# A change to a kernel

A Trainium2 kernel in Tile. Each change is traced through the code before it is run; then its result is given, and at the end why.

## The inputs

From the reference program:

~~~python
D_MODEL = 1024
BATCH = 1
SEQ = 512
DEPTH = 2
N_EVEN = (DEPTH + 1) // 2
N_ODD = DEPTH // 2
RMS_EPS = 1e-6
MLA_HEADS = 8
MLA_NOPE = 64
MLA_ROPE = 32
MLA_V = 64
Q_LORA = 384
KV_LORA = 256
ROPE_BASE = 10000.0
Q_BLOCK = 128
MLA_OUT = MLA_HEADS * MLA_V
MLA_COLS = Q_LORA + KV_LORA + MLA_ROPE
RWKV_HEAD = 64
RWKV_DIM = D_MODEL // 2
RWKV_HEADS = RWKV_DIM // RWKV_HEAD
DECAY_LORA = 64
AAA_LORA = 64
GATE_LORA = 128
RWKV_GN_EPS = RWKV_HEAD * 1e-5
RWKV_COLS = 3 * RWKV_DIM + DECAY_LORA + AAA_LORA + GATE_LORA
IN_EVEN = MLA_COLS + RWKV_COLS
MIX_EVEN = MLA_OUT + RWKV_DIM
HG_K = 128
HG_HEADS = D_MODEL // HG_K
HG_V = D_MODEL // HG_HEADS
HG_QK_DIM = HG_HEADS * HG_K
HG_V_DIM = HG_HEADS * HG_V
HG_CHUNK = 32
IN_ODD = 2 * HG_QK_DIM + 2 * HG_V_DIM
FFN_HIDDEN = -(-8 * D_MODEL // (3 * 256)) * 256
kernel_name = 'hybrid_mla_rwkv7_hgrn2_adaln'
_first_inputs = setup_inputs
~~~

The reference program's inputs, by name, type and shape:

~~~text
x: float32 [1, 512, 1024]
c: float32 [1, 1024]
positions: int32 [1, 512]
ada_w: float32 [2, 1024, 6144]
ada_b: float32 [2, 6144]
norm_mix: float32 [2, 1024]
norm_ffn: float32 [2, 1024]
w_in_even: float32 [1, 1024, 2464]
mla_q_norm: float32 [1, 384]
mla_w_uq: float32 [1, 384, 768]
mla_kv_norm: float32 [1, 256]
mla_w_ukv: float32 [1, 256, 1024]
rwkv_mu: float32 [1, 1792]
rwkv_w0: float32 [1, 512]
rwkv_w2: float32 [1, 64, 512]
rwkv_a0: float32 [1, 512]
rwkv_a2: float32 [1, 64, 512]
rwkv_g2: float32 [1, 128, 512]
rwkv_k_k: float32 [1, 512]
rwkv_k_a: float32 [1, 512]
rwkv_r_k: float32 [1, 8, 64]
rwkv_ln_w: float32 [1, 512]
rwkv_ln_b: float32 [1, 512]
w_out_even: float32 [1, 1024, 1024]
w_in_odd: float32 [1, 1024, 4096]
hg_lb_logits: float32 [2, 1024]
hg_out_norm: float32 [1, 128]
w_out_odd: float32 [1, 1024, 1024]
ffn_w_gate: float32 [2, 1024, 2816]
ffn_w_up: float32 [2, 1024, 2816]
ffn_w_down: float32 [2, 2816, 1024]
final_norm: float32 [1024]
~~~

## The kernel

This version passes the check below. Parts that the changes do not touch are left out, as marked.

~~~python
from contextlib import ExitStack
from itertools import cycle
import numpy as np
import concourse.bass as bass
import concourse.tile as tile
from concourse import mybir
F32 = mybir.dt.float32
F32R = mybir.dt.float32r
I32 = mybir.dt.int32
NX = 2
MJ, MK = 2, 1
HEAD_OUT = (1, 2, 2, 3)
ADA_A = [1, 2, 1, 0]
ADA_H = [1, 3, 2, 2, 5, 2, 1, 4]
BF16 = mybir.dt.bfloat16
U8 = mybir.dt.uint8
AF = mybir.ActivationFunctionType
ALU = mybir.AluOpType
AX = mybir.AxisListType
PSUM = bass.MemoryType.PSUM
P = 128
T = 512
D = 1024
KT = 8
NB = 4
HID = 2816
HT = 22
C_DEC = float(np.exp(-0.5))
EPS = 1e-6
SCALE = 96.0 ** -0.5
NEG = -1.0e30
TWO_PI = 6.283185307179586
PI2_A = 6.28125
MAGIC = 12582912.0
def _cut(v, bits):
    m, e = np.frexp(v)
    return float(np.ldexp(np.floor(m * 2.0 ** bits), e - bits))
PI2_B = _cut(TWO_PI - PI2_A, 11)
PI2_C = float(np.float32(TWO_PI - PI2_A - PI2_B))
INV_FREQ = np.array([
    1.0, 0.5623413324356079, 0.3162277638912201, 0.17782793939113617, 0.10000000149011612,
    0.05623412877321243, 0.03162277862429619, 0.017782794311642647, 0.009999999776482582,
    0.005623413249850273, 0.003162277862429619, 0.0017782794311642647, 0.0010000000474974513,
    0.000562341301701963, 0.0003162277862429619, 0.00017782794020604342], np.float32)
class Cols:
    def __init__(self):
        self.at, self.n = {}, 0
    def add(self, name, n):
        self.at[name] = (self.n, n)
        self.n += n
PRM = Cols()
for _n, _k in (("ada_b", 96), ("norm_mix", 16), ("norm_ffn", 16), ("final_norm", 8),
               ("q_norm", 3), ("kv_norm", 2), ("mu", 14), ("w0", 4), ("a0", 4), ("k_k", 4),
               ("k_a", 4), ("r_k", 4), ("ln_b", 4), ("ln_w", 4), ("lb", 16), ("out_norm", 1)):
    PRM.add(_n, _k)
CST = Cols()
for _n, _k in (("ident", 128), ("cent", 128), ("BB", 128), ("B2", 2)):
    CST.add(_n, _k)
MSK = Cols()
for _n, _k in (("rw", 256), ("hg", 80), ("diag", 32)):
    MSK.add(_n, _k)
def _const_arrays():
    c = np.zeros((P, CST.n), np.float32)
    m = np.zeros((P, MSK.n), np.float32)
    i = np.arange(P)
    def put(a, cols, name, v):
        o, n = cols.at[name]
        a[:, o:o + n] = v
    put(c, CST, "ident", np.eye(P))
    causal = np.where(np.arange(T)[None] <= i[:, None] + 3 * P, 0.0, NEG).astype(np.float32)
    put(c, CST, "BB", i[:, None] // 64 == i[None] // 64)
    put(c, CST, "cent", np.eye(P) - (i[:, None] // 64 == i[None] // 64) / 64.0)
    e = (i[:64, None] % 32 == i[None] % 32).astype(np.float32)
    put(c, CST, "B2", np.stack([i < 64, i >= 64], 1))
    s, t = i[:, None] % 64, i[None] % 64
    even = np.where(i[None] < 64, s <= t, s < t)
    odd = np.where(i[None] < 64, s < t, s <= t)
    put(m, MSK, "rw", np.concatenate([even, odd], 1))
    s = i[:, None]
    lv = []
    s, j = s % 32, np.arange(32)
    for b in (1, 2, 4, 8, 16):
        tr = j[(j // b) % 2 == 1][None]
        lv.append((s // b + 1 == tr // b) & ((s // b) % 2 == 0))
    put(m, MSK, "hg", np.concatenate(lv, 1))
    put(m, MSK, "diag", s == j[None])
    return c, m, e, causal
def _build(tc, I, out, dbg=None):
    nc = tc.nc
    with ExitStack() as ctx:
        _body(ctx, tc, nc, I, out, dbg or {})
def _body(ctx, tc, nc, I, out, dbg):
    V, S_, G, TE = nc.vector, nc.scalar, nc.gpsimd, nc.tensor
    cnt = [0]
    def nm(s):
        cnt[0] += 1
        return f"{s}_{cnt[0]}"
    def pools(stack, *specs, space=None):
        def make(bufs, n=T, dt=F32):
            tag = nm("p")
            kw = {"space": space} if space else {}
            pool = stack.enter_context(tc.tile_pool(name=tag, bufs=bufs, **kw))
            return lambda d=None: pool.tile([P, n], d or dt, tag=tag, name=nm("t"))
        return [make(*sp) if isinstance(sp, tuple) else make(sp) for sp in specs]
    cp = ctx.enter_context(tc.tile_pool(name="cp", bufs=1))
    WR, WH, WL = pools(ctx, (2, 1024), (2, 1024, F32R), (2, 1024, F32R))
    tp = ctx.enter_context(tc.tile_pool(name="tp", bufs=8))
    X_, = pools(ctx, 8)
    TB = {1: 4, 2: 4, 4: 8, 8: 6}
    def t_(n, dt=F32, own=""):
        return tp.tile([P, n], dt, tag=f"t{n}{own}", name=nm("t"), bufs=4 if own else TB[n])
    def dump(name, ap):
        if name in dbg:
            nc.sync.dma_start(out=dbg[name], in_=ap)
    def load(pool, name, n, dt=F32):
        t = pool.tile([P, n], dt, name="c_" + name)
        nc.sync.dma_start(out=t, in_=I[name])
        return t
    cond = cp.tile([P, D], F32, name="cond")
    nc.sync.dma_start(out=cond[0:1], in_=I["c"])
    condT = load(cp, "cT", KT)
    cst = cp.tile([P, CST.n], F32, name="cst")
    nc.sync.dma_start(out=cst[:, :P], in_=I["cst"][:, :P])
    xT = [X_() for _ in range(KT)]
    for k in range(KT):
        nc.sync.dma_start(out=xT[k], in_=I["xT"][k])
    prm = load(cp, "prm", PRM.n)
    ones, means = cp.tile([P, 1], F32, name="ones"), cp.tile([P, 2], F32, name="means")
    V.memset(ones, 1.0)
    V.memset(means[:, 0:1], 1.0 / 256)
    V.memset(means[:, 1:2], 1.0 / 384)
    msk = cp.tile([P, MSK.n], U8, name="msk")
    def pr(name, j=0, n=1):
        o, _ = PRM.at[name]
        return prm[:, o + j:o + j + n]
    def cs_(name):
        o, n = CST.at[name]
        return cst[:, o:o + n]
    def mk(name, j=0, n=None):
        o, w = MSK.at[name]
        return msk[:, o + j:o + j + (n or w)]
    ident = cs_("ident")
    blk = lambda b: slice(b * P, (b + 1) * P)
    c4 = lambda t: t.rearrange("p (c t) -> p c t", c=4)
    c8 = lambda t: t.rearrange("p (c t) -> p c t", c=8)
    def split(raw, hi, lo, n=T):
        S_.copy(hi[:, :n], raw[:, :n])
        V.tensor_tensor(out=lo[:, :n], in0=raw[:, :n], in1=hi[:, :n].bitcast(F32), op=ALU.subtract)
    wsets, wnext = [(WR, WH, WL)], [0]
    def wload(ap, n, keep=False):
        wnext[0] += 1
        R, H, L = wsets[wnext[0] % len(wsets)]
        raw = R()
        nc.sync.dma_start(out=raw[:, :n], in_=ap)
        hi, lo = H(), L()
        split(raw, hi, lo, n)
        return (hi, lo, raw) if keep else (hi, lo)
    def mm3(ps, w, offs, xs, first=True, last=True):
        n = len(offs)
        hi, lo = w
        for q, o in enumerate(offs):
            xh, xl = xs[q]
            a, b = hi[:, o:o + P], lo[:, o:o + P]
            TE.matmul(ps, a, xh, start=first and q == 0, stop=False)
            TE.matmul(ps, b, xh, start=False, stop=False)
            TE.matmul(ps, a, xl, start=False, stop=last and q == n - 1)
    OFF = [k * P for k in range(KT)]
    early = []
    def dense(PA, ap, xs):
        w = early.pop(0) if early else wload(ap, len(xs) * P)
        ps = PA()
        mm3(ps, w, OFF[:len(xs)], xs)
        return ps
    def rsqrt(src, n, mul, add, cap=None, own=""):
        v = t_(n, own=own)
        V.tensor_scalar(out=v, in0=src, scalar1=mul, scalar2=add, op0=ALU.mult, op1=ALU.add)
        y = t_(n, I32, own)
        V.tensor_scalar(out=y, in0=v.bitcast(I32), scalar1=-0.5, scalar2=float(0x5F3759DF), op0=ALU.mult, op1=ALU.add)
        y = y.bitcast(F32)
        a = t_(n, own=own)
        V.scalar_tensor_tensor(out=a, in0=y, scalar=-0.5, in1=y, op0=ALU.mult, op1=ALU.mult)
        V.tensor_tensor(out=a, in0=a, in1=v, op=ALU.mult)
        z = t_(n, own=own)
        V.scalar_tensor_tensor(out=z, in0=a, scalar=1.5, in1=y, op0=ALU.add, op1=ALU.mult)
        V.tensor_tensor(out=a, in0=z, in1=z, op=ALU.mult)
        V.tensor_tensor(out=a, in0=a, in1=v, op=ALU.mult)
        V.scalar_tensor_tensor(out=v, in0=a, scalar=-10.0 / 3.0, in1=a, op0=ALU.add, op1=ALU.mult)
        V.tensor_scalar(out=v, in0=v, scalar1=0.375, scalar2=1.875, op0=ALU.mult, op1=ALU.add)
        y = t_(n, own=own)
        V.tensor_tensor(out=y, in0=z, in1=v, op=ALU.mult)
        if cap is not None:
            V.tensor_single_scalar(out=y, in_=y, scalar=cap, op=ALU.min)
        return y
    def transpose4(ps, src):
        for b in range(NB):
            TE.transpose(ps[:, blk(b)], src[:, blk(b)], ident)
    class Stats:
        def __init__(self, n, alloc):
            self.n, self.alloc, self.acc, self.last = n, alloc, None, None
        def close(self):
            V.tensor_tensor(out=self.acc, in0=self.acc, in1=self.last, op=ALU.add)
            self.last = None
        def add(self, x):
            if self.acc is None:
                self.acc = self.last
            elif self.last is not None:
                V.tensor_tensor(out=self.acc, in0=self.acc, in1=self.last, op=ALU.add)
            self.last = self.alloc()
            S_.activation(self.last, x, AF.Square)
        def end(self, PB):
            ps = PB()
            ts = [t for t in (self.acc, self.last) if t is not None]
            for t in ts:
                for b in range(NB):
                    TE.matmul(ps[:, b:b + 1], t[:, blk(b)], ones, start=t is ts[0] and b == 0,
                              stop=t is ts[-1] and b == NB - 1)
            return rsqrt(ps[:, :NB], NB, 1.0 / self.n, EPS)
    def token_bc(y, PB):
        ps = PB()
        for b in range(NB):
            TE.matmul(ps[:, blk(b)], y[:, b:b + 1].to_broadcast([P, P]), ident, start=b == 0, stop=b == NB - 1)
        return ps
    S_.activation(cond[0:1], cond[0:1], AF.Silu)
    S_.activation(condT, condT, AF.Silu)
    half_b = cp.tile([P, 96], F32, name="half_b")
    V.tensor_single_scalar(out=half_b, in_=pr("ada_b", 0, 96), scalar=0.5, op=ALU.mult)
    mods = [cp.tile([P, 48], F32, name=f"mod{l}") for l in range(2)]
    gA = [[cp.tile([P, KT], F32, name=f"gA{l}{s}") for s in range(2)] for l in range(2)]
    def ada(l, j, alloc):
        a = t_(2, own="a")
        n, q = 0, 0
        while n < D:
            w = alloc()
            m = w.shape[1]
            nc.sync.dma_start(out=w, in_=I[f"ada{l}"][j, :, n:n + m])
            V.scalar_tensor_tensor(out=w, in0=w, scalar=1.0, in1=cond[:, n:n + m],
                                   op0=ALU.mult, op1=ALU.mult, accum_out=a[:, q:q + 1])
            n, q = n + m, q + 1
        i = 48 * l + j
        if q == 1:
            scales(l, j, a[:, 0:1], bias=pr("ada_b", i))
        else:
            scales(l, j, a, bias=half_b[:, i:i + 1], accum_out=mods[l][:, j:j + 1])
    def ada_pe(l, j, ap, w, ps):
        nc.sync.dma_start(out=w, in_=ap)
        for k in range(KT):
            TE.matmul(ps, w[:, blk(k)], condT[:, k:k + 1], start=k == 0, stop=k == KT - 1)
        scales(l, j, ps, bias=pr("ada_b", 48 * l + j))
    def scales(l, j, src, **kw):
        mod = mods[l][:, j:j + 1]
        S_.activation(mod if "accum_out" not in kw else src, src, AF.Identity, **kw)
        for s, name, o in ((0, "norm_mix", 8), (1, "norm_ffn", 32)):
            if o <= j < o + 8:
                g = pr(name, 8 * l + j - o)
                S_.activation(gA[l][s][:, j - o:j - o + 1], mod, AF.Identity, scale=g, bias=g)
    def mod_tile(l, s, k, rb, M_, H_):
        sh = 24 * s + k
        u = M_()
        V.scalar_tensor_tensor(out=u, in0=xT[k], scalar=gA[l][s][:, k:k + 1], in1=rb, op0=ALU.mult, op1=ALU.mult)
        b = mods[l][:, sh:sh + 1]
        hi, lo = H_(), H_()
        S_.activation(hi, u, AF.Identity, bias=b)
        V.scalar_tensor_tensor(out=lo, in0=u, scalar=b, in1=hi.bitcast(F32), op0=ALU.add, op1=ALU.subtract)
        return hi, lo
    def norm_h(l, s, y, M_, H_, PB):
        rb = token_bc(y, PB)
        return [mod_tile(l, s, k, rb, M_, H_) for k in range(KT)]
    def residual(ps, k, gate, stats):
        V.scalar_tensor_tensor(out=xT[k], in0=ps, scalar=gate, in1=xT[k], op0=ALU.mult, op1=ALU.add)
        if stats:
            stats.add(xT[k])
    def ahead(l, s, ap, nxt, xg, ps, bp, rb):
        hi, lo, raw = wload(ap, D, keep=True)
        for k in range(KT):
            mm3(ps, (hi, lo), [k * P], [xg[k]], first=k == 0, last=k == KT - 1)
        for k in range(KT):
            TE.matmul(bp[:, 0:1], raw[:, blk(k)], mods[l][:, 24 * s + k:24 * s + k + 1],
                      start=k == 0, stop=k == KT - 1)
        b = t_(1, own="b")
        S_.copy(b, bp[:, 0:1])
        early.extend(wload(n, D) for n in nxt)
        def end():
            w = WR()
            t, rbs = w[:, :T], w[:, T:]
            S_.copy(rbs, rb)
            V.tensor_tensor(out=t, in0=ps, in1=rbs, op=ALU.mult)
            return t, b, rbs
        return end
    def scaled(l, s, k, alloc):
        g = gA[l][s][:, k:k + 1]
        hi, lo = alloc(), alloc()
        S_.activation(hi, xT[k], AF.Copy, scale=g)
        V.scalar_tensor_tensor(out=lo, in0=xT[k], scalar=g, in1=hi.bitcast(F32), op0=ALU.mult, op1=ALU.subtract)
        return hi, lo
    def ffn(l, rb, first, extra=(), nxt=None):
        with ExitStack() as st:
            M_, A_, AD = pools(st, 8, (22, T, F32R), (2, 1024))
            PA = lambda: next(banks)()
            todo = list(extra)
            due = [0.0]
            def more(n):
                due[0] += n
                while todo and due[0] >= 1:
                    due[0] -= 1
                    ada(*todo.pop(0), AD)
            hs = [mod_tile(l, 1, k, rb, M_, H_) for k in range(KT)]
            first = first()
            stats = Stats(D, M_)
            nh = HT // 2
            xg = []
            for half in range(2):
                acts = []
                for j in range(half * nh, half * nh + nh):
                    sg = M_()
                    if j == 0:
                        S_.activation(sg, first[0], AF.Silu, bias=first[1])
                    else:
                        S_.activation(sg, dense(PA, I[f"fg{l}"][j], hs), AF.Silu)
                    V.tensor_tensor(out=sg, in0=dense(PA, I[f"fu{l}"][j], hs), in1=sg, op=ALU.mult)
                    hi, lo = A_(), A_()
                    split(sg, hi, lo)
                    acts.append((hi, lo))
                    more(MJ)
                for k in range(KT):
                    ps = PA()
                    o = half * nh * P
                    mm3(ps, wload(I[f"fd{l}"][k, :, o:o + 6 * P], 6 * P), OFF[:6], acts[:6], last=False)
                    mm3(ps, wload(I[f"fd{l}"][k, :, o + 6 * P:o + nh * P], 5 * P), OFF[:5], acts[6:], first=False)
                    residual(ps, k, mods[l][:, 40 + k:41 + k], half and stats)
                    if half and nxt is not None:
                        xg.append(scaled(l + 1, 0, k, H_))
                    more(MK)
            rb = token_bc(stats.end(PB), PB)
            return rb, ahead(l + 1, 0, nxt[0], nxt[1:], xg, PA(), PB(), rb) if nxt is not None else None
    later = iter(range(16, 40))
    def gates(n, alloc):
        for _ in range(n):
            ada(0, next(later), alloc)
    with ExitStack() as l0:
        AB, RP, M_ = pools(l0, (1, 8 * 1024), 21, 20)
        HR = lambda: M_(F32R)
        lp = l0.enter_context(tc.tile_pool(name="lp", bufs=1))
        yh = [None] * KT
        pairs = [None] * 4
        e_all = lp.tile([P, 32], F32, name="e_all")
        bv = [lp.tile([P, T], F32, name=f"bv{p}") for p in range(4)]
        causal = lp.tile([P, T], BF16, name="causal")
        trig = lp.tile([P, T], F32, name="trig")
        onesr = M_()[0:1, :P]
        V.memset(onesr, 1.0)
        with ExitStack() as st:
            PC, = pools(st, 2, space=PSUM)
            for q in range(2):
                ps, cq = PC(), cond[:, q * T:(q + 1) * T]
                TE.matmul(ps, onesr, cq[0:1], start=True, stop=True)
                (V.tensor_copy if q else S_.copy)(cq, ps)
            n = NB * 16
            w, full = M_(), M_()
            pos, freq = full[:, :NB].bitcast(I32), w[:, 2 * n:2 * n + 16]
            nc.sync.dma_start(out=pos, in_=I["pos"])
            nc.sync.dma_start(out=freq, in_=I["freq"])
            posf = t_(4)
            V.tensor_copy(posf, pos)
            ang, turns = w[:, :n], w[:, n:2 * n]
            V.tensor_tensor(out=ang.rearrange("p (b f) -> p b f", b=NB), in0=posf.unsqueeze(2).to_broadcast([P, NB, 16]),
                            in1=freq.unsqueeze(1).to_broadcast([P, NB, 16]), op=ALU.mult)
            def reduce(turn, consts):
                V.tensor_scalar(out=turns, in0=ang, scalar1=1.0 / turn, scalar2=MAGIC, op0=ALU.mult, op1=ALU.add)
                V.tensor_scalar(out=turns, in0=turns, scalar1=-MAGIC, scalar2=None, op0=ALU.add)
                for c in consts:
                    V.scalar_tensor_tensor(out=ang, in0=turns, scalar=-c, in1=ang, op0=ALU.mult, op1=ALU.add)
            reduce(TWO_PI * 4096.0, [c * 4096.0 for c in (PI2_A, PI2_B, PI2_C)])
            reduce(TWO_PI, (PI2_A, PI2_B, PI2_C))
            small = ang.rearrange("p (b f) -> p b f", b=NB)
            ang, turns = full[:, :4 * n], full[:, 4 * n:]
            big = ang.rearrange("p (b s f) -> p b s f", b=NB, s=4)
            V.tensor_scalar(out=big[:, :, 0:2], in0=small.unsqueeze(2).to_broadcast([P, NB, 2, 16]),
                            scalar1=float(np.float32(np.pi / 2)), scalar2=None, op0=ALU.add)
            V.tensor_scalar(out=big[:, :, 2], in0=small, scalar1=-1.0, scalar2=None, op0=ALU.mult)
            V.tensor_copy(big[:, :, 3], small)
            reduce(TWO_PI, (TWO_PI,))
            V.tensor_scalar(out=ang, in0=ang, scalar1=3.1415925, scalar2=-3.1415925, op0=ALU.min, op1=ALU.max)
            sin = M_()
            S_.activation(sin.rearrange("p (b w s) -> p b w s", b=NB, w=2),
                          ang.rearrange("p (b s) -> p b s", b=NB).unsqueeze(2).to_broadcast([P, NB, 2, 64]), AF.Sin)
            ps = PC()
            transpose4(ps, sin)
            S_.copy(trig, ps)
            dump("trig", trig)
        A_all = AB()
        A5 = A_all.rearrange("p (e g w q f) -> p e g w q f", e=2, g=4, w=2, q=4)
        A4 = [A5[:, :, c // 2, c % 2] for c in range(8)]
        chunk = lambda t, c: t[c // 4][:, (c // 2 % 2) * 256 + (c % 2) * P:(c // 2 % 2) * 256 + (c % 2) * P + P]
        SCA, = pools(l0, (1, 1024))
        with ExitStack() as ph:
            RT, = pools(ph, 9)
            pp = ph.enter_context(tc.tile_pool(name="pp", bufs=1))
            omu = pp.tile([P, 14], F32, name="omu")
            V.tensor_scalar(out=omu, in0=pr("mu", 0, 14), scalar1=-1.0, scalar2=1.0, op0=ALU.mult, op1=ALU.add)
            oka = pp.tile([P, 4], F32, name="oka")
            V.tensor_scalar(out=oka, in0=pr("k_a", 0, 4), scalar1=-1.0, scalar2=1.0, op0=ALU.mult, op1=ALU.add)
            rst = pp.tile([P, T], F32, name="rst")
            G.memset(rst, 1.0)
            G.memset(c8(rst)[:, :, 0:1], 0.0)
            def shifted(j, ps, alloc):
                o = alloc()
                S_.activation(o, ps, AF.Copy, scale=omu[:, j:j + 1])
                V.scalar_tensor_tensor(out=o[:, 1:], in0=ps[:, :T - 1], scalar=pr("mu", j), in1=o[:, 1:],
                                       op0=ALU.mult, op1=ALU.add)
                return o
            hs = []
            with ExitStack() as st:
                PA, PP = pools(st, 6, 2, space=PSUM)
                ss, cols = PP(), PP()
                for k in range(KT):
                    sq = M_()
                    S_.activation(sq, xT[k], AF.Square)
                    for b in range(NB):
                        TE.matmul(ss[:, b:b + 1], sq[:, blk(b)], ones, start=k == 0 and b == 0,
                                  stop=k == KT - 1 and b == NB - 1)
                rb = token_bc(rsqrt(ss[:, :NB], NB, 1.0 / D, EPS), PP)
                ps6 = [PA() for _ in range(6)]
                for k in range(KT):
                    for j in (8 + k, k):
                        if k < 2:
                            i = 2 * k + (j < 8)
                            ada_pe(0, j, I["ada0p"][i], A_all[:, 1024 * i:1024 * i + 1024], cols[:, i:i + 1])
                        else:
                            ada(0, j, RP)
                    hs.append(mod_tile(0, 0, k, rb, M_, HR))
                    w = wload(I["win0a"][k], 768)
                    for j in range(6):
                        mm3(ps6[j], w, [j * P], [hs[k]], first=k == 0, last=k == KT - 1)
                pre = {j: shifted(j, ps6[j], RT if j == 0 else RP if j in (1, 4) else X_) for j in (5, 4, 0, 2, 3, 1)}
            G.memset(A_all, 0.0)
            PS, PT, PO = pools(l0, 2, 1, 1, space=PSUM)
            PP, PA1, PA2 = pools(ph, 1, 1, 2, space=PSUM)
            banks = cycle((PA2, PA2, PA1))
            PA = lambda: next(banks)()
            nc.sync.dma_start(out=cst[:, P:], in_=I["cst"][:, P:])
            g2 = load(lp, "g2", T)
            w = RT()
            nc.sync.dma_start(out=w, in_=I["causal"])
            V.tensor_copy(causal, w)
            w2a2 = load(pp, "w2a2", T)
            for o in range(0, MSK.n, T):
                n = min(T, MSK.n - o)
                w = RT()
                nc.sync.dma_start(out=w[:, :n], in_=I["msk"][:, o:o + n])
                V.tensor_copy(msk[:, o:o + n], w[:, :n])
            def rw_prep(p, d, wa):
                k, r, v = d["k"], d["r"], d["v"]
                zw = PT()
                TE.matmul(zw, w2a2[0:64, blk(p)], wa[0:64], start=True, stop=True)
                sw = RT()
                S_.activation(sw, zw, AF.Sigmoid, bias=pr("w0", p))
                za = PO()
                TE.matmul(za, w2a2[64:128, blk(p)], wa[64:128], start=True, stop=True)
                a = RT()
                S_.activation(a, za, AF.Sigmoid, bias=pr("a0", p))
                cs = RT()
                S_.activation(cs, k, AF.Square, scale=pr("k_k", p))
                ss = PP()
                for b in range(NB):
                    TE.matmul(ss[:, 2 * b:2 * b + 2], cs[:, blk(b)], cs_("B2"), start=b == 0, stop=b == NB - 1)
                ri = rsqrt(ss[:, :8], 8, 1.0, 0.0, cap=1e12)
                V.tensor_copy(c8(cs), ri.unsqueeze(2).to_broadcast([P, 8, 64]))
                yield
                rb = PP()
                transpose4(rb, cs)
                kk = RT()
                V.scalar_tensor_tensor(out=kk, in0=k, scalar=pr("k_k", p), in1=rb, op0=ALU.mult, op1=ALU.mult)
                pi = RT()
                V.tensor_tensor_scan(pi, rst, sw, 0.0, ALU.mult, ALU.add)
                mid = t_(8)
                V.tensor_copy(mid.unsqueeze(2), c8(pi)[:, :, 31:32])
                V.tensor_tensor(out=c8(pi), in0=c8(pi), in1=mid.unsqueeze(2).to_broadcast([P, 8, 64]),
                                op=ALU.subtract)
                pw = sw
                S_.activation(pw, pi, AF.Exp, scale=-C_DEC)
                S_.activation(pi, pi, AF.Exp, scale=C_DEC)
                pm, pn = t_(8), t_(8)
                S_.activation(pm, mid, AF.Exp, scale=C_DEC)
                S_.activation(pn, mid, AF.Exp, scale=-C_DEC)
                V.tensor_tensor(out=e_all[:, 8 * p:8 * p + 7].unsqueeze(2), in0=c8(pw)[:, 0:7, 63:64],
                                in1=pn[:, 1:8].unsqueeze(2), op=ALU.mult)
                k2 = cs
                S_.activation(k2, a, AF.Identity, scale=pr("k_a", p), bias=oka[:, p:p + 1])
                V.tensor_tensor(out=k2, in0=k2, in1=k, op=ALU.mult)
                rk = k
                V.scalar_tensor_tensor(out=rk, in0=r, scalar=pr("r_k", p), in1=k2, op0=ALU.mult, op1=ALU.mult)
                yield
                bp = PP()
                TE.matmul(bp, cs_("BB"), rk, start=True, stop=True)
                V.tensor_tensor(out=bv[p], in0=bp, in1=v, op=ALU.mult)
                S_.activation(bv[p], bv[p], AF.Identity, bias=pr("ln_b", p))
                ar, bk = [RP(), RP()], [RP(), RP()]
                g2v = lambda t, q: t[:, 256 * q:256 * q + 256].rearrange("p (g t) -> p g t", g=2)
                g4v = lambda t, q: t[:, 256 * q:256 * q + 256].rearrange("p (g w t) -> p g w t", g=2, w=2)
                inner = lambda t: t.rearrange("p (g x) -> p g x", g=2)[:, :, 64:192]
                inner4 = lambda t: t.rearrange("p (g w t) -> p g w t", g=2, w=4)[:, :, 1:3, :]
                outer = lambda t: t.rearrange("p (g w t) -> p g w t", g=2, w=4)[:, :, 0:4:3, :]
                for q in range(2):
                    V.tensor_tensor(out=inner(ar[q])[:, :, 1:], in0=g2v(kk, q)[:, :, 1:],
                                    in1=g2v(pw, q)[:, :, :P - 1], op=ALU.mult)
                    V.tensor_tensor(out=inner4(ar[q])[:, :, :, 0:1], in0=g4v(kk, q)[:, :, :, 0:1],
                                    in1=pm[:, 4 * q:4 * q + 4].rearrange("p (g w) -> p g w", g=2).unsqueeze(3),
                                    op=ALU.mult)
                    V.tensor_tensor(out=outer(ar[q]), in0=g4v(r, q), in1=g4v(pw, q), op=ALU.mult)
                V.scalar_tensor_tensor(out=kk, in0=kk, scalar=-1.0, in1=a, op0=ALU.mult, op1=ALU.mult)
                for q in range(2):
                    V.tensor_tensor(out=inner(bk[q]), in0=g2v(kk, q), in1=g2v(pi, q), op=ALU.mult)
                    V.tensor_tensor(out=outer(bk[q]), in0=g4v(k2, q), in1=g4v(pi, q), op=ALU.mult)
                pairs[p] = dict(ar=ar, bk=bk, v=v)
            sc = SCA()
            sc5 = sc.rearrange("p (j g h) -> p g h j", j=32, g=4)
            def a_mats(p):
                for hp in range(2):
                    rows = slice(64 * hp, 64 * hp + 64)
                    for w in range(2):
                        ps = (PT, PO)[w]()
                        for g in range(4):
                            c = 2 * g + w
                            TE.matmul(ps[:, blk(g)], chunk(pairs[p]["bk"], c)[rows], chunk(pairs[p]["ar"], c)[rows],
                                      start=g == 0, stop=g == 3)
                        dst = A5[:, hp, :, w, p]
                        V.copy_predicated(dst, mk("rw", P * w, P).unsqueeze(1).to_broadcast([P, 4, P]), c4(ps))
                        o = 64 - 64 * w
                        for b in range(2):
                            rr = slice(o + 32 * b, o + 32 * b + 32)
                            S_.copy(sc5[rr, :, 4 * hp + p], dst[rr, :, o + 32 * b:o + 32 * b + 32])
            proj = lambda j, alloc: pre[j] if j < 6 else shifted(j, dense(PA, I["win0"][j - 6], hs), alloc)
            wa = proj(0, RT)
            S_.activation(wa[0:64], wa[0:64], AF.Tanh)
            todo = iter(())
            for p in range(4):
                d = {}
                d["k"] = proj(2 + 3 * p, X_)
                next(todo, None)
                d["r"] = proj(3 + 3 * p, X_)
                for _ in todo:
                    pass
                if p:
                    a_mats(p - 1)
                d["v"] = proj(4 + 3 * p, RP)
                if p == 0:
                    sg = proj(1, RP)
                    S_.activation(sg, sg, AF.Sigmoid)
                todo = rw_prep(p, d, wa)
                next(todo)
                gates(ADA_A[p], RP)
            for _ in todo:
                pass
            a_mats(3)
        with ExitStack() as ph:
            RM, = pools(ph, 4)
            Rm = []
            with ExitStack() as st:
                SC, GS = pools(st, (2, 1024), (2, 256))
                tmp_, = pools(st, (2, 1024))
                PG, = pools(st, 2, space=PSUM)
# ... lines 562 to 565 left out
                def at(t, row, col, *dims):
                    return bass.AP(tensor=t.tensor, offset=t.offset + 32 * row + col,
                                   ap=[list(t.ap[0])] + [list(d) for d in dims])
# ... lines 569 to 620 left out
            with ExitStack() as st:
                XS, YS, YN, UV, BN, SN = pools(st, 1, 2, 1, 3, 2, (2, 256))
                PX, PU, PT_ = pools(st, 2, 1, 1, space=PSUM)
# ... lines 624 to 629 left out
                def natural(g):
                    ps = PT_()
                    for p in range(4):
                        TE.matmul(ps[:, blk(p)], pairs[p]["v"][:, blk(g)], cs_("cent"), start=p == 0, stop=p == 3)
                    ev, od = UV(), UV()
                    S_.copy(ev[0:64], ps[0:64])
                    S_.copy(od[64:128], ps[64:128])
                    G.memset(ev[64:128], 0.0)
                    G.memset(od[0:64], 0.0)
                    return ev, od
# ... lines 640 to 680 left out
                def finish(c, uv, xy, yo, ys):
                    yrow = slice(yo, yo + 64)
                    for h in range(8):
                        TE.matmul(xy[yrow, h64(h)], A4[c][:, h % 2, h // 2, yrow], uv[:, h64(h)],
                                  start=c == 0 and h == 0, stop=h == 7, tile_position=(0, yo))
                    S_.copy(ys[yrow], xy[yrow])
                def group_norm(g, ys):
# ... lines 688 to 697 left out
                    for p in range(4):
                        V.scalar_tensor_tensor(out=yf[:, blk(p)], in0=ps[:, blk(p)], scalar=pr("ln_w", p),
                                               in1=bv[p][:, blk(g)], op0=ALU.mult, op1=ALU.add)
                    ps = PT_()
# ... lines 702 to 709 left out
                def keys(c):
                    ps = PT_()
                    for p in range(4):
                        TE.transpose(ps[:, blk(p)], chunk(pairs[p]["bk"], c), ident)
                    bn = BN()
                    S_.copy(bn, ps)
                    return bn
# ... lines 717 to 735 left out
        for j in range(5):
            ps = dense(PS, I["winl"][j], hs)
            gain = pr("kv_norm", j) if j < 2 else pr("q_norm", j - 2)
            hi, lo = (HR(), HR()) if j < 2 else (X_(F32R), X_(F32R))
            S_.activation(hi, ps, AF.Copy, scale=gain)
# ... lines 741 to 749 left out
        ps = dense(PS, I["winl"][5], hs)
        kr = M_()
        S_.copy(kr[0:64], ps[0:64])
        rkq = lp.tile([P, 12], F32, name="rkq")
        rs = rsqrt(sums[:, :8], 8, 1.0, EPS, own="l")
        V.tensor_copy(rkq[:, :8], rs)
        V.tensor_single_scalar(out=rkq[:, 8:12], in_=rs[:, 4:8], scalar=-SCALE, op=ALU.mult)
        V.tensor_tensor(out=kr[0:64], in0=kr[0:64], in1=trig[0:64], op=ALU.mult)
        kr4, em = PS(), M_()
        nc.sync.dma_start(out=em[0:64, :P], in_=I["E"])
        TE.matmul(kr4, em[0:64, :P], kr[0:64], start=True, stop=True)
        kT = [M_(), M_()]
        for q in range(2):
            rope = slice(64, 128) if q == 0 else slice(0, 64)
            S_.copy(kT[q][rope], kr4[rope])
        wv = wload(I["wv"], 1024)
        vn = [M_() for _ in range(NB)]
        for b in range(NB):
            ps = PS()
# ... lines 769 to 773 left out
            S_.activation(vn[b], ps, AF.Copy, scale=rkq[:, b:b + 1])
        rbk = M_()
        V.tensor_copy(c4(rbk), rkq[:, 0:4].unsqueeze(2).to_broadcast([P, NB, P]))
        ps = PO()
# ... lines 778 to 782 left out
        def scores(h, i):
# ... lines 784 to 792 left out
            if i == 0:
                qps = PS()
                mm3(qps, mla["w"], [par * 384 + k * P for k in range(3)], cq)
                qt = M_()
                S_.copy(qt[nope], qps[nope])
                V.tensor_tensor(out=qt[rope], in0=qps[rope], in1=trig[rope], op=ALU.mult)
# ... lines 799 to 803 left out
            V.tensor_tensor_reduce(out=sps[:, :nk], in0=sps[:, :nk], in1=causal[:, 3 * P - i * P:], scale=rkq[:, 8 + i:9 + i],
                                   scalar=3.0e38, op0=ALU.add, op1=ALU.min, accum_out=mn)
            pt = M_()
            S_.activation(pt[:, :nk], sps[:, :nk], AF.Exp, bias=mn, scale=-1.0,
                          accum_out=mla["sum", h][:, i:i + 1])
            return pt
        def values(h, i, pt):
# ... lines 811 to 815 left out
            for j in range(i + 1):
                TE.transpose(tps[:, blk(j)], pt[:, blk(j)], ident)
            pT = M_()
            S_.copy(pT[:, :nk], tps[:, :nk])
            for j in range(i + 1):
# ... lines 821 to 837 left out
        PR, = pools(l0, 4, space=PSUM)
        xs = []
        def out_rwkv(n):
            for _ in range(n):
                k = len(xs)
                x = RP()
                nc.sync.dma_start(out=x, in_=I["xT"][k])
                ps = dense(PR, I["wo0"][k, :, T:], yh[4:])
                V.scalar_tensor_tensor(out=x, in0=ps, scalar=mods[0][:, 16 + k:17 + k], in1=x,
                                       op0=ALU.mult, op1=ALU.add)
                xs.append(x)
        before = None
# ... lines 850 to 860 left out
        xg = []
        for k in range(KT):
            ps = dense((PS, PR)[k % 2], I["wo0"][k, :, :T], yh[:4])
            xT[k] = X_()
            V.scalar_tensor_tensor(out=xT[k], in0=ps, scalar=mods[0][:, 16 + k:17 + k], in1=xs[k],
                                   op0=ALU.mult, op1=ALU.add)
            stats.add(xT[k])
            xg.append(scaled(0, 1, k, HR if k < 6 else lambda: RP(F32R)))
        rb = token_bc(stats.end(PO), PO)
        first = ahead(0, 1, I["fg0"][0], [], xg, PR(), PT(), rb)()
    for k in range(KT):
        dump(f"x1_{k}", xT[k])
    wsets.append(pools(ctx, (2, 1024), (2, 1024, F32R), (2, 1024, F32R)))
    H_, = pools(ctx, (16, T, F32R))
    PA, PB, PC, PD = pools(ctx, 3, 2, 2, 1, space=PSUM)
# ... lines 876 to 878 left out
    with ExitStack() as l1:
        M_, R_, C_, Z_, N_, D_, O_ = pools(l1, 8, 10, 8, (4, 256), (2, P), (2, P), (16, T, F32R))
        lp = l1.enter_context(tc.tile_pool(name="lp1", bufs=1))
        lb, olb = lp.tile([P, 8], F32, name="lb"), lp.tile([P, 8], F32, name="olb")
        l0_, l1_ = pr("lb", 0, 8), pr("lb", 8, 8)
        mx, e0, e1 = t_(8), t_(8), t_(8)
        V.tensor_tensor(out=mx, in0=l0_, in1=l1_, op=ALU.max)
        V.tensor_tensor(out=e0, in0=l0_, in1=mx, op=ALU.subtract)
        V.tensor_tensor(out=e1, in0=l1_, in1=mx, op=ALU.subtract)
        S_.activation(e0, e0, AF.Exp)
        S_.activation(e1, e1, AF.Exp)
        V.tensor_tensor(out=mx, in0=e0, in1=e1, op=ALU.add)
        V.reciprocal(mx, mx)
        V.tensor_tensor(out=e0, in0=e0, in1=mx, op=ALU.mult)
        V.tensor_tensor(out=e1, in0=e1, in1=mx, op=ALU.mult)
        V.tensor_tensor(out=e1, in0=e0, in1=e1, op=ALU.add)
        V.tensor_tensor(out=lb, in0=e1, in1=e0, op=ALU.subtract)
        V.tensor_scalar(out=olb, in0=lb, scalar1=-1.0, scalar2=1.0, op0=ALU.mult, op1=ALU.add)
        hs = [mod_tile(1, 0, k, rb, M_, H_) for k in range(KT)]
        oh = []
        first = first()
# ... lines 900 to 917 left out
        def hg_mix(h, f, kk, q, vt, gt):
# ... lines 919 to 972 left out
            S = None
            for c in range(NB):
# ... lines 975 to 978 left out
                if c < NB - 1:
# ... lines 980 to 987 left out
                    S = n
# ... lines 989 to 995 left out
            transpose4(ps, sq)
            V.scalar_tensor_tensor(out=gt, in0=ps, scalar=pr("out_norm"), in1=gt, op0=ALU.mult, op1=ALU.mult)
            hi, lo = O_(), O_()
            split(gt, hi, lo)
# ... lines 1000 to 1003 left out
        xg = []
        for k in range(KT):
            residual(dense((PA, PA, PA, PB)[k % 4], I["wo1"][k], oh), k, mods[1][:, 16 + k:17 + k], stats)
            xg.append(scaled(1, 1, k, H_))
        rb = token_bc(stats.end(PB), PB)
        first = ahead(1, 1, I["fg1"][0], [I["fu1"][0], I["fg1"][1], I["fu1"][1]][:NX], xg, PA(), PB(), rb)
    for k in range(KT):
        dump(f"x3_{k}", xT[k])
    rb, _ = ffn(1, rb, first)
    with ExitStack() as st:
        M_, = pools(st, 12)
        for k in range(KT):
            o = M_()
            V.scalar_tensor_tensor(out=o, in0=xT[k], scalar=pr("final_norm", k), in1=rb, op0=ALU.mult, op1=ALU.mult)
            nc.sync.dma_start(out=out[k], in_=o)
def _tiles(w, cols=None):
    k, n = w.shape
    return w.reshape(k // P, P, n // P, P).transpose(2, 1, 0, 3).reshape(n // P, P, k)
def _layout(x, c, positions, ada_w, ada_b, norm_mix, norm_ffn, w_in_even, mla_q_norm, mla_w_uq, mla_kv_norm,
            mla_w_ukv, rwkv_mu, rwkv_w0, rwkv_w2, rwkv_a0, rwkv_a2, rwkv_g2, rwkv_k_k, rwkv_k_a, rwkv_r_k,
            rwkv_ln_w, rwkv_ln_b, w_out_even, w_in_odd, hg_lb_logits, hg_out_norm, w_out_odd, ffn_w_gate,
            ffn_w_up, ffn_w_down, final_norm):
    a = {}
    a["xT"] = x[0].T.reshape(KT, P, T)
    col = lambda v: v.reshape(-1, P).T
    w = w_in_even[0]
# ... lines 1030 to 1036 left out
    mu = rwkv_mu[0][order - rw]
    a["win0a"] = w[:, order[:768]].reshape(KT, P, 768)
    a["win0"] = _tiles(w[:, order[768:]])
    wk = w[:, 640:672]
# ... lines 1041 to 1057 left out
    for l in range(2):
# ... lines 1059 to 1061 left out
        a[f"ada{l}"] = ada_w[l].T.reshape(48, P, D)
    cols = dict(ada_b=col(ada_b), norm_mix=col(norm_mix), norm_ffn=col(norm_ffn),
                final_norm=col(final_norm), q_norm=col(mla_q_norm), kv_norm=col(mla_kv_norm), mu=col(mu),
                w0=col(rwkv_w0), a0=col(rwkv_a0), k_k=col(rwkv_k_k), k_a=col(rwkv_k_a), r_k=col(rwkv_r_k),
                ln_b=col(rwkv_ln_b), ln_w=col(rwkv_ln_w), lb=col(hg_lb_logits), out_norm=col(hg_out_norm))
    a["prm"] = np.concatenate([cols[n] for n in PRM.at], 1)
    a["c"], a["cT"] = c, c.reshape(KT, P).T
    a["ada0p"] = _tiles(ada_w[0])[[8, 0, 9, 1]]
    a["freq"] = np.broadcast_to(INV_FREQ, (P, 16))
    a["pos"] = positions[0].astype(np.int32).reshape(NB, P).T
    a["cst"], a["msk"], a["E"], a["causal"] = _const_arrays()
    return {k: np.ascontiguousarray(v) for k, v in a.items()}
def kernel(**inputs):
# ... lines 1075 to 1078 left out
    I = {k: nc.dram_tensor(f"in_{k}", v.shape, mybir.dt.from_np(v.dtype), kind="ExternalInput").ap()
         for k, v in arrays.items()}
    out = nc.dram_tensor("out_0", (KT, P, T), F32, kind="ExternalOutput").ap()
    with tile.TileContext(nc) as tc:
        _build(tc, I, out)
    r = run_bass_kernel_spmd(nc, [{f"in_{k}": v for k, v in arrays.items()}], core_ids=[0])
# ... lines 1085 to 1087 left out
~~~

## The check

Each version is built for the chip and then run in the instruction-level simulator with its race detector on. The run must end, and the outputs must be finite and agree with the reference within bounds. A version can fail by a data race, a semaphore race, a deadlock, NaN or inf, wrong values, a read of memory that it has not written, or a refusal by the build. The simulator fills memory that was never written with NaN and refuses most reads of bytes that still belong to an earlier tile. Tile gives a tile its slot at its first write; tiles of one tag take their slots in the order in which the code first writes them, while other ready work may be reordered; a deadlock over slots is found when the kernel is built.

## Change 1, to the kernel above

~~~diff
--- before.py
+++ after.py
@@ -122,9 +122,7 @@
     cst = cp.tile([P, CST.n], F32, name="cst")
     nc.sync.dma_start(out=cst[:, :P], in_=I["cst"][:, :P])
     xT = [X_() for _ in range(KT)]
-    for k in range(KT):
-        nc.sync.dma_start(out=xT[k], in_=I["xT"][k])
-    prm = load(cp, "prm", PRM.n)
+    prm = cp.tile([P, PRM.n], F32, name="prm")
     ones, means = cp.tile([P, 1], F32, name="ones"), cp.tile([P, 2], F32, name="means")
     V.memset(ones, 1.0)
     V.memset(means[:, 0:1], 1.0 / 256)
@@ -346,6 +344,15 @@
         bv = [lp.tile([P, T], F32, name=f"bv{p}") for p in range(4)]
         causal = lp.tile([P, T], BF16, name="causal")
         trig = lp.tile([P, T], F32, name="trig")
+        n = NB * 16
+        w, full = M_(), M_()
+        pos, freq = full[:, :NB].bitcast(I32), w[:, 2 * n:2 * n + 16]
+        nc.sync.dma_start(out=pos, in_=I["pos"])
+        nc.sync.dma_start(out=freq, in_=I["freq"])
+        for k in range(KT):
+            nc.sync.dma_start(out=xT[k], in_=I["xT"][k])
+            if k == 3:
+                nc.sync.dma_start(out=prm, in_=I["prm"])
         onesr = M_()[0:1, :P]
         V.memset(onesr, 1.0)
         with ExitStack() as st:
@@ -354,11 +361,6 @@
                 ps, cq = PC(), cond[:, q * T:(q + 1) * T]
                 TE.matmul(ps, onesr, cq[0:1], start=True, stop=True)
                 (V.tensor_copy if q else S_.copy)(cq, ps)
-            n = NB * 16
-            w, full = M_(), M_()
-            pos, freq = full[:, :NB].bitcast(I32), w[:, 2 * n:2 * n + 16]
-            nc.sync.dma_start(out=pos, in_=I["pos"])
-            nc.sync.dma_start(out=freq, in_=I["freq"])
             posf = t_(4)
             V.tensor_copy(posf, pos)
             ang, turns = w[:, :n], w[:, n:2 * n]
~~~

### Trace

1. Hunks in order.
 - Hunk 1, at the head of `_body`: removes the eight `nc.sync.dma_start(out=xT[k], in_=I["xT"][k])` and replaces `prm = load(cp, "prm", PRM.n)` by a bare `prm = cp.tile([P, PRM.n], F32, name="prm")`. It touches the X_ tag (8 slots), the pool cp and the sync queue.
 - Hunk 2, in the `l0` block after `trig`: adds `n`, `w, full = M_(), M_()`, the views `pos` and `freq`, their two loads, the eight xT loads, and the `prm` load at `k == 3`. It touches the M_ tag (20 slots), X_ and cp.
 - Hunk 3, inside the PC block: removes the same five lines of `n`, `w`, `full`, `pos`, `freq` and the two loads.
 - No PSUM bank and no hand-written semaphore is altered.

2. The tile for `prm`. `load` made a tile `[P, n]` of F32 named "c_prm" and issued its DMA. The new line makes the same shape in the same pool under the name "prm". PRM.n is 96+16+16+8+3+2+14+4·8+16+1. The eight groups of 4 are w0, a0, k_k, k_a, r_k, ln_b and ln_w, which is seven, so 28 rather than 32; the sum is 200 columns, 800 bytes per partition. The size is unchanged, so space does not move. The default tag would be the variable or given name; no other printed cp tile is called "prm" (the others are cond, c_cT, cst, ones, means, msk, half_b, mod0/1, gA..). There is no sharing of slots here.

3. xT: who reads it before the new load? `xT = [X_() for _ in range(KT)]` still stands at the head, so the eight handles exist. Between the head and the new loop the code only defines functions: `mod_tile`, `residual` and `scaled` name `xT[k]` inside bodies that are called later. The first executed read is `S_.activation(sq, xT[k], AF.Square)` in the phase block, well after the new loop, which runs k = 0 (xT[0]), k = 3 (xT[3], then prm), k = 7 (xT[7]). X_ has 8 slots, and no other X_() tile is written before: `shifted(..., X_)` comes in `pre`, later. Slot order is xT[0..7], as before. This part holds.

4. The M_ tag. Before, `onesr` was first written by its memset, then `full` (pos load), then `w` (freq load). Now the first writes are `full`, `w`, `onesr`. Three of 20 slots are taken, and no earlier M_ tile exists in `l0`; `sin` follows as a fourth. No write has to wait for a release, so no cycle over slots is formed.

5. The views `pos` and `freq`. With n = 64, `freq` is `w[:, 128:144]` and `pos` is `full[:, :4]` as I32. `posf` reads `pos`, and `ang`/`turns` take `w[:, 0:64]` and `w[:, 64:128]`, clear of columns 128..143. `freq` is read by the tensor_tensor before `ang, turns` are rebound to `full`. Is `n` changed between? The xT loop uses `k` only, and the PC block uses `q`, `ps`, `cq`. `n` is still 64 at `ang, turns = w[:, :n], w[:, n:2 * n]`. Inner functions have their own `n`. Dependencies follow the tile accesses, so the loads are waited on by the copies.

6. prm: list every use, in the order in which the code executes. `pr(name, j, n)` returns `prm[:, o + j:o + j + n]`. The only write of `prm` now is `nc.sync.dma_start(out=prm, in_=I["prm"])`, at k = 3 of the loop inside `with ExitStack() as l0`. Is there a call of `pr` that executes, rather than being defined, above that block? The definitions of `scales`, `ada` and `ada_pe` hold `pr` inside their bodies and are called from the phase block. But the body of `_body`, between `token_bc` and `mods`, runs this at once:
 `half_b = cp.tile([P, 96], F32, name="half_b")`
 `V.tensor_single_scalar(out=half_b, in_=pr("ada_b", 0, 96), scalar=0.5, op=ALU.mult)`.
 It stands after the two Silu activations and before `mods`, well above `later = iter(range(16, 40))` and `l0`. No hunk moves or removes it.

7. What does this read see? "ada_b" is the first entry of PRM, so `in_` is `prm[:, 0:96]`, 384 bytes on each of 128 partitions. In traced order the accesses of prm are: read by the vector engine for half_b; write by the DMA at k = 3; then the reads in `ada_pe`, `ada`, `omu` and the others. Tile derives its edges from that access history. For the first read there is no earlier write, so no read-after-write edge exists. Against the later DMA the edge runs the other way: write-after-read, so the load is held until half_b has been computed. Can reordering rescue it? The edge forbids it: the scheduler may not put the DMA before the read. On every schedule half_b is therefore computed from bytes of prm that nothing has written.

8. Does anything else write those bytes first? cp has bufs=1 and opens first, and the only writer by name is the DMA. Nothing aliases the tile. A tile also gets its slot at its first write, and this read stands before it. So the instruction names memory that was either never written, which the simulator fills with NaN, or is not yet assigned.

9. Is the value used? `half_b[:, i:i + 1]` is the bias in `scales(l, j, a, bias=..., accum_out=...)` whenever `q` is 2, that is, when the allocated tile has 512 columns: `ada(0, j, RP)` for k = 2..7 and `gates` where it is called with `RP`. The results go to `mods[0]` and `gA`, and so into `mod_tile`. The damage would spread to the output if the read itself were let through. It is not dead code.

10. Remaining places, briefly. `omu` and `oka` read prm after the load in program order, so an edge orders them. The `cond` broadcasts depend on the first load and on `onesr`, whose memset still precedes its matmul. `lb` and the later layers read prm much later. DMA completion is waited for through the dependency. No second fault appears. The left-out lines cannot place a write of prm above `half_b`, since that stretch is printed in full.

11. Weighing. The certain fault on every schedule is the read of `pr("ada_b", 0, 96)` before the only write of `prm`. It is met near the start of the program, before any value could reach an output. It may be reported as the unwritten read itself, or as NaN if the simulator only passes the fill on; a refusal when the tile has no slot is a further shape. By its nature it is a read of memory never written, and that is the forecast. Wrong finite values are unlikely, as the bytes are not finite.

Verdict before the run: it reads memory that it has not written, or goes out of bounds (chance of passing: 3 in 100).

### Result

The version read memory that it had not written, or went out of bounds.

~~~text
RuntimeError: Attempt to read data for sbuf tensor prm_87 (id: 17) accessed memory that's uninitialized
~~~

## Trying a fix

Steps 6 and 7 found this fault: the message's prm_87 is the tile `prm`, read as uninitialized by the `half_b` instruction. The repair must trace that instruction after the load at `k == 3` and before the first `ada` call; the load itself can stay where the change put it.

~~~diff
--- before.py
+++ after.py
@@ -222,5 +222,4 @@
     S_.activation(condT, condT, AF.Silu)
     half_b = cp.tile([P, 96], F32, name="half_b")
-    V.tensor_single_scalar(out=half_b, in_=pr("ada_b", 0, 96), scalar=0.5, op=ALU.mult)
     mods = [cp.tile([P, 48], F32, name=f"mod{l}") for l in range(2)]
     gA = [[cp.tile([P, KT], F32, name=f"gA{l}{s}") for s in range(2)] for l in range(2)]
@@ -390,4 +389,5 @@
             S_.copy(trig, ps)
             dump("trig", trig)
+        V.tensor_single_scalar(out=half_b, in_=pr("ada_b", 0, 96), scalar=0.5, op=ALU.mult)
         A_all = AB()
         A5 = A_all.rearrange("p (e g w q f) -> p e g w q f", e=2, g=4, w=2, q=4)
~~~

The only read of `prm` traced above its load now follows it, so the vector engine waits for that DMA. Every use of `half_b` is in `scales`, reached from `ada`, which is first called in the later phase block. The tile keeps its own place in cp, so space and slot counts stay equal. A small risk remains that the early stop hid a fault in the moved xT, pos or freq loads, but their printed readers all come later. Chance of passing: 95 in 100.

The patched version passed the check.

The run confirms that the patch cures the fault: the multiply keeps its inputs and is now traced after the load. It was not run on a chip. The moved loads stay as the change put them; the patch gives up only the multiply's early place, and directly after the `prm` load would serve too.

## Why change 1 failed

The deciding rule comes from the code and the message: a read traced before a tile's only write gets no producer, and the later write can only be ordered after it. Before the change, the early `prm = load(cp, "prm", PRM.n)` protected the `half_b` line. A chip would be harmed too, though not run: `half_b` would be half of whatever SBUF held, and it is the bias in `scales` whenever `ada` ends with `q` at 2.

The trace in hindsight. Step 6 decided it, by separating the `pr` calls inside function bodies from the one that runs at once; step 7 added that the only edge to the load is write-after-read. Step 3 is false where it says that before the new loop "the code only defines functions": the memsets, both Silu activations and the `half_b` multiply also execute there; its conclusion for `xT` still holds, as none of these reads `xT`. Step 2 first writes the sum with 4·8 and speaks of eight groups, which is false (it would give 204); it corrects itself to seven groups and 200 columns. Step 7 lists `omu` after `ada_pe` and `ada`, but it is traced before their first calls; nothing rests on that. The result settles the open shape in steps 8 and 11: the simulator refused the read itself, the build did not object to a missing slot, and no NaN report came first. The patched version passed, so no second fault was hidden behind the first in this check.

To carry over. When a load is moved later, list every use of its tile that executes during tracing, including uses through a helper such as `pr`, and check that none stands above the new place; calls inside function bodies count only where the function is called.
